# Scratch-tile tags in the Winograd-style cells of the feed-forward input projection, and the slots those cells share with the transposing turns

A Trainium2 kernel in Tile, reviewed for correctness before it was run.

## The reference

~~~python
import jax, jax.numpy as jnp
from jax import lax
import numpy as np
D_MODEL = 2048
BATCH = 1
SEQ = 256
DEPTH = 1
HEAD_DIM = 128
N_HEADS_DSA = 8
N_HEADS_MOBA = 8
KV_LATENT = 256
IDX_HEADS = 16
IDX_DIM = 64
DSA_TOPK_MAX = 256
MOBA_BLOCK = 256
MOBA_TOPK_MAX = 3
N_MEM = 256
N_HEADS_MEM = 4
D_FF = -(-8 * D_MODEL // (3 * 256)) * 256
ATTN_Q_BLOCK = 128
MOBA_Q_BLOCK = 64
DSA_WIDTH = N_HEADS_DSA * HEAD_DIM
MOBA_WIDTH = N_HEADS_MOBA * HEAD_DIM
MEM_WIDTH = N_HEADS_MEM * HEAD_DIM
SPLIT_SIZES = (DSA_WIDTH, KV_LATENT, IDX_HEADS * IDX_DIM, IDX_DIM, IDX_HEADS,
               MOBA_WIDTH, MOBA_WIDTH, MOBA_WIDTH, D_MODEL, D_MODEL)
IN_WIDTH = sum(SPLIT_SIZES)
ALPHA = (2.0 * DEPTH) ** 0.25
BETA = (8.0 * DEPTH) ** -0.25
LN_EPS = 1e-5
kernel_name = 'hybrid_dsa_moba_gated_deepnorm'
def layer_norm(x, g, b):
    xf = x.astype(jnp.float32)
    mu = xf.mean(-1, keepdims=True)
    var = jnp.square(xf - mu).mean(-1, keepdims=True)
    return ((xf - mu) * lax.rsqrt(var + LN_EPS) * g.astype(jnp.float32) + b.astype(jnp.float32)).astype(x.dtype)
def rms_norm(x, g):
    xf = x.astype(jnp.float32)
    return (xf * lax.rsqrt(jnp.mean(xf * xf, -1, keepdims=True) + LN_EPS) * g.astype(jnp.float32)).astype(x.dtype)
def alibi_slopes(n):
    return jnp.asarray([2.0 ** (-8.0 * (i + 1) / n) for i in range(n)], dtype=jnp.float32)
def dsa_attention(q, c_kv, q_idx, k_idx, w_idx, w_uk, w_uv):
    S = q.shape[0]
    topk = min(DSA_TOPK_MAX, S // 4)
    slopes = alibi_slopes(N_HEADS_DSA)
    q_lat = jnp.einsum('shd,hdc->shc', q, w_uk)
    key_pos = jnp.arange(S)
    idx_scale = IDX_DIM ** -0.5
    w_scale = IDX_HEADS ** -0.5
    def block(i):
        t0 = i * ATTN_Q_BLOCK
        qi = lax.dynamic_slice_in_dim(q_idx, t0, ATTN_Q_BLOCK, 0)
        wi = lax.dynamic_slice_in_dim(w_idx, t0, ATTN_Q_BLOCK, 0)
        ql = lax.dynamic_slice_in_dim(q_lat, t0, ATTN_Q_BLOCK, 0)
        qpos = t0 + jnp.arange(ATTN_Q_BLOCK)
        logits = jnp.einsum('thd,sd->ths', qi, k_idx, preferred_element_type=jnp.float32) * idx_scale
        score = jnp.einsum('th,ths->ts', wi.astype(jnp.float32) * w_scale, jax.nn.relu(logits))
        score = jnp.where(key_pos[None, :] <= qpos[:, None], score, -jnp.inf)
        _, sel = lax.top_k(score, topk)
        valid = sel <= qpos[:, None]
        c_sel = c_kv[sel]
        s = jnp.einsum('thc,tkc->thk', ql, c_sel, preferred_element_type=jnp.float32) * (HEAD_DIM ** -0.5)
        dist = (qpos[:, None] - sel).astype(jnp.float32)
        s = s - slopes[None, :, None] * dist[:, None, :]
        s = jnp.where(valid[:, None, :], s, -jnp.inf)
        p = jax.nn.softmax(s, axis=-1).astype(c_kv.dtype)
        return jnp.einsum('thk,tkc->thc', p, c_sel)
    o_lat = lax.map(block, jnp.arange(S // ATTN_Q_BLOCK)).reshape(S, N_HEADS_DSA, KV_LATENT)
    o = jnp.einsum('shc,hcd->shd', o_lat, w_uv)
    return o.reshape(S, DSA_WIDTH)
def moba_attention(q, k, v):
    S, H, Dh = q.shape
    n_blk = -(-S // MOBA_BLOCK)
    pad = n_blk * MOBA_BLOCK - S
    kb = jnp.pad(k, ((0, pad), (0, 0), (0, 0))).reshape(n_blk, MOBA_BLOCK, H, Dh).transpose(2, 0, 1, 3)
    vb = jnp.pad(v, ((0, pad), (0, 0), (0, 0))).reshape(n_blk, MOBA_BLOCK, H, Dh).transpose(2, 0, 1, 3)
    k_mean = kb.astype(jnp.float32).mean(axis=2)
    n_sel = min(MOBA_TOPK_MAX, n_blk - 1)
    n_past = n_sel * MOBA_BLOCK
    slopes = alibi_slopes(H)
    scale = Dh ** -0.5
    offs = jnp.arange(MOBA_BLOCK)
    blk_ids = jnp.arange(n_blk)
    head_ix = jnp.arange(H)[None, :, None]
    def block(i):
        t0 = i * MOBA_Q_BLOCK
        qi = lax.dynamic_slice_in_dim(q, t0, MOBA_Q_BLOCK, 0)
        qpos = t0 + jnp.arange(MOBA_Q_BLOCK)
        own = t0 // MOBA_BLOCK
        k_own = lax.dynamic_index_in_dim(kb, own, axis=1, keepdims=False)
        v_own = lax.dynamic_index_in_dim(vb, own, axis=1, keepdims=False)
        own_pos = own * MOBA_BLOCK + offs
        s_own = jnp.einsum('thd,hkd->thk', qi, k_own, preferred_element_type=jnp.float32) * scale
        s_own = s_own - slopes[None, :, None] * (qpos[:, None] - own_pos[None, :]).astype(jnp.float32)[:, None, :]
        s_own = jnp.where((own_pos[None, :] <= qpos[:, None])[:, None, :], s_own, -jnp.inf)
        if n_sel == 0:
            p = jax.nn.softmax(s_own, axis=-1).astype(v.dtype)
            return jnp.einsum('thk,hkd->thd', p, v_own)
        gate = jnp.einsum('thd,hnd->thn', qi.astype(jnp.float32), k_mean)
        gate = jnp.where(blk_ids[None, None, :] < own, gate, -jnp.inf)
        _, sel = lax.top_k(gate, n_sel)
        k_sel = kb[head_ix, sel]
        v_sel = vb[head_ix, sel].reshape(MOBA_Q_BLOCK, H, n_past, Dh)
        pos_sel = sel[..., None] * MOBA_BLOCK + offs
        s_sel = jnp.einsum('thd,thnkd->thnk', qi, k_sel, preferred_element_type=jnp.float32) * scale
        s_sel = s_sel - slopes[None, :, None, None] * (qpos[:, None, None, None] - pos_sel).astype(jnp.float32)
        s_sel = jnp.where((sel < own)[..., None], s_sel, -jnp.inf).reshape(MOBA_Q_BLOCK, H, n_past)
        s = jnp.concatenate([s_sel, s_own], axis=-1)
        p = jax.nn.softmax(s, axis=-1).astype(v.dtype)
        return (jnp.einsum('thk,thkd->thd', p[..., :n_past], v_sel)
                + jnp.einsum('thk,hkd->thd', p[..., n_past:], v_own))
    o = lax.map(block, jnp.arange(S // MOBA_Q_BLOCK))
    return o.reshape(S, H * Dh)
def hybrid_mixer(x, w_in, b_gate, kv_norm_g, idx_k_norm_g, idx_k_norm_b, w_uk, w_uv, w_o_dsa, w_o_moba, w_out):
    B, S, _ = x.shape
    points = np.cumsum(SPLIT_SIZES)[:-1].tolist()
    proj = x @ w_in
    q_dsa, c_kv, q_idx, k_idx, w_idx, q_m, k_m, v_m, ga, gb = jnp.split(proj, points, axis=-1)
    c_kv = rms_norm(c_kv, kv_norm_g)
    k_idx = layer_norm(k_idx, idx_k_norm_g, idx_k_norm_b)
    q_dsa = q_dsa.reshape(B, S, N_HEADS_DSA, HEAD_DIM)
    q_idx = q_idx.reshape(B, S, IDX_HEADS, IDX_DIM)
    o_a = jax.vmap(dsa_attention, in_axes=(0, 0, 0, 0, 0, None, None))(q_dsa, c_kv, q_idx, k_idx, w_idx, w_uk, w_uv)
    hm = (B, S, N_HEADS_MOBA, HEAD_DIM)
    o_b = jax.vmap(moba_attention)(q_m.reshape(hm), k_m.reshape(hm), v_m.reshape(hm))
    g_a = jax.nn.sigmoid(ga + b_gate[0])
    g_b = jax.nn.sigmoid(gb + b_gate[1])
    merged = g_a * (o_a @ w_o_dsa) + g_b * (o_b @ w_o_moba)
    return merged @ w_out
def mem_cross_attention(x, mem, w_q, w_kv, w_o):
    B, S, _ = x.shape
    q = (x @ w_q).reshape(B, S, N_HEADS_MEM, HEAD_DIM)
    k, v = jnp.split(mem @ w_kv, 2, axis=-1)
    k = k.reshape(B, N_MEM, N_HEADS_MEM, HEAD_DIM)
    v = v.reshape(B, N_MEM, N_HEADS_MEM, HEAD_DIM)
    s = jnp.einsum('bshd,bmhd->bhsm', q, k, preferred_element_type=jnp.float32) * (HEAD_DIM ** -0.5)
    p = jax.nn.softmax(s, axis=-1).astype(x.dtype)
    o = jnp.einsum('bhsm,bmhd->bshd', p, v).reshape(B, S, MEM_WIDTH)
    return o @ w_o
def swiglu(x, w_in, w_out):
    g, u = jnp.split(x @ w_in, 2, axis=-1)
    return (jax.nn.silu(g) * u) @ w_out
def setup_inputs(seed: int = 0) -> dict:
    key = jax.random.key(seed)
    ks = jax.random.split(key, 20)
    f32 = jnp.float32
    def nrm(k, shape, scale):
        return jax.random.normal(k, shape, f32) * scale
    v_off = sum(SPLIT_SIZES[:7])
    col_scale = jnp.ones((IN_WIDTH,), f32).at[v_off:v_off + MOBA_WIDTH].set(BETA)
    kv_scale = jnp.ones((2 * MEM_WIDTH,), f32).at[MEM_WIDTH:].set(BETA)
    return {
        'x': nrm(ks[0], (BATCH, SEQ, D_MODEL), 1.0),
        'mem': nrm(ks[1], (BATCH, N_MEM, D_MODEL), 1.0),
        'w_in': nrm(ks[2], (DEPTH, D_MODEL, IN_WIDTH), D_MODEL ** -0.5) * col_scale,
        'b_gate': nrm(ks[3], (DEPTH, 2, D_MODEL), 0.02),
        'kv_norm_g': 1.0 + nrm(ks[4], (DEPTH, KV_LATENT), 0.02),
        'idx_k_norm_g': 1.0 + nrm(ks[5], (DEPTH, IDX_DIM), 0.02),
        'idx_k_norm_b': nrm(ks[6], (DEPTH, IDX_DIM), 0.02),
        'w_uk': nrm(ks[7], (DEPTH, N_HEADS_DSA, HEAD_DIM, KV_LATENT), HEAD_DIM ** -0.5),
        'w_uv': nrm(ks[8], (DEPTH, N_HEADS_DSA, KV_LATENT, HEAD_DIM), BETA * KV_LATENT ** -0.5),
        'w_o_dsa': nrm(ks[9], (DEPTH, DSA_WIDTH, D_MODEL), BETA * DSA_WIDTH ** -0.5),
        'w_o_moba': nrm(ks[10], (DEPTH, MOBA_WIDTH, D_MODEL), BETA * MOBA_WIDTH ** -0.5),
        'w_out': nrm(ks[11], (DEPTH, D_MODEL, D_MODEL), BETA * D_MODEL ** -0.5),
        'w_q_mem': nrm(ks[12], (DEPTH, D_MODEL, MEM_WIDTH), D_MODEL ** -0.5),
        'w_kv_mem': nrm(ks[13], (DEPTH, D_MODEL, 2 * MEM_WIDTH), D_MODEL ** -0.5) * kv_scale,
        'w_o_mem': nrm(ks[14], (DEPTH, MEM_WIDTH, D_MODEL), BETA * MEM_WIDTH ** -0.5),
        'w_ffn_in': nrm(ks[15], (DEPTH, D_MODEL, 2 * D_FF), BETA * D_MODEL ** -0.5),
        'w_ffn_out': nrm(ks[16], (DEPTH, D_FF, D_MODEL), BETA * D_FF ** -0.5),
        'ln_g': 1.0 + nrm(ks[17], (DEPTH, 3, D_MODEL), 0.02),
        'ln_b': nrm(ks[18], (DEPTH, 3, D_MODEL), 0.02),
    }
def reference(x, mem, w_in, b_gate, kv_norm_g, idx_k_norm_g, idx_k_norm_b, w_uk, w_uv, w_o_dsa, w_o_moba,
              w_out, w_q_mem, w_kv_mem, w_o_mem, w_ffn_in, w_ffn_out, ln_g, ln_b):
    for l in range(DEPTH):
        y = hybrid_mixer(x, w_in[l], b_gate[l], kv_norm_g[l], idx_k_norm_g[l], idx_k_norm_b[l], w_uk[l], w_uv[l],
                         w_o_dsa[l], w_o_moba[l], w_out[l])
        x = layer_norm(ALPHA * x + y, ln_g[l, 0], ln_b[l, 0])
        y = mem_cross_attention(x, mem, w_q_mem[l], w_kv_mem[l], w_o_mem[l])
        x = layer_norm(ALPHA * x + y, ln_g[l, 1], ln_b[l, 1])
        y = swiglu(x, w_ffn_in[l], w_ffn_out[l])
        x = layer_norm(ALPHA * x + y, ln_g[l, 2], ln_b[l, 2])
    return x
_drawn_inputs = setup_inputs
def setup_inputs(seed=0):
    import zlib
    import numpy as np
    out = dict(_drawn_inputs(seed))
    spreads = {}
    factors = {'b_gate': 8.0, 'kv_norm_g': 8.0, 'idx_k_norm_g': 8.0, 'idx_k_norm_b': 8.0}
    for name, (base, spread) in spreads.items():
        noise = np.random.default_rng([zlib.crc32(name.encode()), seed]).standard_normal(out[name].shape)
        drawn = base * np.exp(spread * noise) if base else spread * noise
        out[name] = __import__('jax').numpy.asarray(drawn.astype(out[name].dtype))
    for name, factor in factors.items():
        out[name] = (out[name] * factor).astype(out[name].dtype)
    return out
~~~

## The kernel before

This version deadlocked:

~~~text
DeadlockException: Deadlock detected!
Tile b8_1302_8458 (needed by I-8868, InstActivation from kernel.py::148) is waiting for a slot of tag 'b8' of pool 'big' (bufs=14); all of that tag's slots are held by b8_1022_6803, b8_1078_7134, b8_1134_7465, b8_1190_7796, b8_1246_8127, b8_689_4608, b8_699_4686, b8_901_6015, b8_902_6016, b8_903_6017, b8_904_6018, b8_917_6129, b8_943_6305, b8_966_6472.
Tile raw_1460_9356 (needed by I-9357, InstDMACopy from kernel.py::768) is waiting for a slot of tag 'raw' of pool 'stream' (bufs=5); all of that tag's slots are held by raw_1442_9253, raw_1443_9255, raw_1454_9305, raw_1456_9322, raw_1458_9339.
Tile tr_1446_9261 (needed by I-9262, InstTensorTensor from kernel.py::785) is waiting for a slot of tag 'tr' of pool 'work' (bufs=2); all of that tag's slots are held by tr_1378_8863, tr_1434_9194.
If the tiles on a line above must be live at the same time, raise bufs= for their tag or give some of them another tag.
  line 884, in kernel: nc = program({n: v.shape for n, v in arrays.items()})
  line 878, in program: with tile.TileContext(nc, schedule_with_timeline_sim=True) as tc:
~~~

~~~python
from contextlib import ExitStack, nullcontext
import numpy as np
import concourse.bass as bass
import concourse.tile as tile
from concourse import mybir
from concourse._compat import with_exitstack
from concourse.masks import make_identity
F32 = mybir.dt.float32
F32R = mybir.dt.float32r
AF = mybir.ActivationFunctionType
ALU = mybir.AluOpType
AX = mybir.AxisListType
P = 128
S = 256
NT = S // P
D = 2048
ND = D // P
HD = 128
NH = 8
LAT = 256
IH = 16
IDIM = 64
TOPK = min(256, S // 4)
NMH = 4
DFF = 5632
C_QD, C_KV, C_QI = 0, 1024, 1280
C_KI, C_QM, C_KM, C_VM = 2304, 2384, 3408, 4432
C_GA, C_GB = 5456, 7504
ALPHA = float(2.0 ** 0.25)
EPS = 1e-5
SCALE = float(HD ** -0.5)
BIG = 1e30
TAKEN = -3e38
KC = 2
NTURN = 2
W = 512
class Side:
    def __init__(self):
        self.queue = []
    def add(self, gen):
        self.queue.append(gen)
    def step(self, n=1):
        while n > 0 and self.queue:
            try:
                next(self.queue[0])
                n -= 1
            except StopIteration:
                self.queue.pop(0)
    def finish(self):
        while self.queue:
            self.step(1)
@with_exitstack
def trunk(ctx: ExitStack, tc: tile.TileContext, a, out: bass.AP):
    nc = tc.nc
    const = ctx.enter_context(tc.tile_pool(name="const", bufs=1))
    big = ctx.enter_context(tc.tile_pool(name="big", bufs=14))
    stream = ctx.enter_context(tc.tile_pool(name="stream", bufs=3))
    work = ctx.enter_context(tc.tile_pool(name="work", bufs=2))
    acc = ctx.enter_context(tc.tile_pool(name="acc", bufs=4, space=bass.MemoryType.PSUM))
    aux = ctx.enter_context(tc.tile_pool(name="aux", bufs=4, space=bass.MemoryType.PSUM))
    dram = ctx.enter_context(tc.tile_pool(name="dram", bufs=6, space=bass.MemoryType.DRAM))
    side = Side()
    last = [None]
    lows = []
    later = []
    def flush():
        for g in list(later):
            try:
                next(g)
            except StopIteration:
                later.remove(g)
    count = [0]
    def nm(s):
        count[0] += 1
        return f"{s}_{count[0]}"
    def b8(dtype=F32R):
        return big.tile([P, D], dtype, tag="b8", name=nm("b8"))
    def ps_aux(dtype=F32):
        return aux.tile([P, W], dtype, tag="aux", name=nm("aux"))
    def ps_acc():
        return acc.tile([P, W], F32, tag="acc", name=nm("acc"))
    def stage(dtype=F32):
        return work.tile([P, W], dtype, tag="stage", name=nm("stage"), bufs=4)
    def f(ap):
        return ap.bitcast(F32)
    class Quad:
        def __init__(self, k=4, t=256):
            self.t = b8()
            self.mixed = False
            self.hi = self.t[:, :1024].rearrange("p (k t) -> p k t", k=k)
            self.lo = self.t[:, 1024:].rearrange("p (k t) -> p k t", k=k)
    def split(hi, lo, src, eng=None):
        nc.scalar.activation(hi, src, AF.Copy)
        return (eng or nc.vector).tensor_tensor(lo, src, f(hi), op=ALU.subtract)
    def behind():
        return tc.issue_after(lows[-1].ins) if lows else nullcontext()
    ident = const.tile([P, P], F32, name="ident")
    make_identity(nc, ident)
    identr = const.tile([P, P], F32R, name="identr")
    nc.vector.tensor_copy(identr, ident)
    mhalf = const.tile([P, 1], F32, name="mhalf")
    nc.gpsimd.memset(mhalf, -0.5)
    dist, dsel = [], []
    for tt in range(NT):
        k = P * (tt + 1)
        di = const.tile([P, k], F32, name=f"dist{tt}")
        nc.gpsimd.iota(di, pattern=[[-1, k]], base=tt * P, channel_multiplier=1,
                       allow_small_or_imprecise_dtypes=True)
        nc.gpsimd.affine_select(out=di, in_=di, pattern=[[-1, k]], compare_op=ALU.is_ge, fill=BIG,
                                base=tt * P, channel_multiplier=1)
        dist.append(di)
        dsel.append(const.tile([P, k], F32, name=f"dsel{tt}"))
    def row_of(src, n, name):
        t = const.tile([P, n], F32, name=name)
        nc.sync.dma_start(t, src.partition_broadcast(P))
        return t
    def bias_chunk(src):
        t = work.tile([P, W], F32, tag="bias", name=nm("bias"), bufs=3)
        nc.sync.dma_start(t, src.partition_broadcast(P))
        return t
    def rstd(dst, var, scale):
        nc.gpsimd.tensor_scalar(dst, var, scale, EPS, op0=ALU.mult, op1=ALU.add)
        nc.gpsimd.tensor_tensor(dst, dst, mhalf, op=ALU.pow)
    def to_quad(q, tt, src):
        p = ps_aux()
        for i in range(4):
            nc.tensor.transpose(p[:, i * P:(i + 1) * P], src[:, i * P:(i + 1) * P], ident)
        sl = slice(tt * P, (tt + 1) * P)
        pv = p.rearrange("p (k t) -> p k t", k=4)
        split(q.hi[:, :, sl], q.lo[:, :, sl], pv)
    def later_quad(q, tt, src):
        to_quad(q, tt, src)
        yield
    def turn(q, src, mixed=True):
        q.mixed = mixed
        yield from turned(q.hi, q.lo, src, mixed)
    def turned(hi, lo, src, mixed):
        n = src.shape[0]
        t = work.tile([P, S // 32, P], F32, tag="turn", name=nm("turn"), bufs=NTURN)[:, :n // 32]
        for i in range(4):
            nc.sync.dma_start(t[32 * i:32 * i + 32], src[:, i * P:(i + 1) * P].rearrange("(t i) c -> i t c", i=32))
        yield
        tr = work.tile([P, 4, S], F32, tag="tr", name=nm("tr"))[:, :, :n]
        v = t.rearrange("p t (j k) -> p k t j", k=4) if mixed else t.rearrange("p t (k j) -> p k t j", k=4)
        with behind():
            for i in range(4):
                nc.vector.transpose(tr[:, i, :], v[:, i])
        nc.scalar.activation(hi, tr, AF.Copy)
        yield
        nc.vector.tensor_tensor(lo, tr, f(hi), op=ALU.subtract)
    def spill():
        return dram.tile([S, W], F32, tag="spill", name=nm("spill"))
    def keep(d, tt, src):
        nc.sync.dma_start(d[tt * P:(tt + 1) * P, :], src)
    def chunk_in(pieces, c, n, held=False, mixed=False, fine=None, eng=None):
        raw = stream.tile([P, KC, W], F32, tag="raw", name=nm("raw"), bufs=5)
        at = 0
        for w in pieces:
            m = w.shape[1]
            if mixed:
                g = c * KC // 4
                rows = w[g * W:(g + 1) * W, :].rearrange("(p k) n -> p k n", k=4)[:, c * KC % 4:c * KC % 4 + KC, :]
            else:
                rows = w[c * KC * P:(c + 1) * KC * P, :].rearrange("(k p) n -> p k n", p=P)
            for k in ([slice(i, i + 1) for i in range(KC)] if fine else [slice(0, KC)]):
                last[0] = nc.sync.dma_start(raw[:, k, at:at + m], rows[:, k, :])
                if fine:
                    next(fine, None)
            at += m
        t = b8() if held else stream.tile([P, D], F32R, tag="hl", name=nm("hl"), bufs=4)
        hi, lo = [t[:, i * KC * W:(i + 1) * KC * W].rearrange("p (k n) -> p k n", k=KC) for i in range(2)]
        for k in ([slice(i, i + 1) for i in range(KC)] if fine else [slice(0, KC)]):
            ins = split(hi[:, k, :n], lo[:, k, :n], raw[:, k, :n], eng)
            if eng is None:
                lows.append(ins)
        return hi, lo
    def chunk_mm(o, act, tt, c, kts, n, w):
        hi, lo = w
        sl = slice(tt * P, (tt + 1) * P)
        for kk in range(KC):
            k = c * KC + kk
            q = act[k // 4]
            xh, xl = q.hi[:, k % 4, sl], q.lo[:, k % 4, sl]
            nc.tensor.matmul(o[:, :n], xh, hi[:, kk, :n], start=k == 0, stop=False)
            nc.tensor.matmul(o[:, :n], xh, lo[:, kk, :n], start=False, stop=False)
            nc.tensor.matmul(o[:, :n], xl, hi[:, kk, :n], start=False, stop=k == kts - 1)
    def product(act, pieces, steps=1, before=None, first=None, seq=0, stream_seq=0, done=None):
        n = sum(w.shape[1] for w in pieces)
        kts = pieces[0].shape[0] // P
        nchunk = kts // KC
        out = [ps_acc() for _ in range(NT)]
        for c in range(nchunk - seq):
            w = chunk_in(pieces, c, n, mixed=act[c * KC // 4].mixed, fine=first if c == 0 else None)
            if first is not None and c == 0:
                for _ in first:
                    pass
            if before is not None:
                before(c)
            for tt in range(NT):
                chunk_mm(out[tt], act, tt, c, kts, n, w)
            flush()
            side.step(steps)
        if seq:
            ws = []
            for i, c in enumerate(range(nchunk - seq, nchunk)):
                ws.append(chunk_in(pieces, c, n, held=i >= stream_seq, mixed=act[c * KC // 4].mixed))
                chunk_mm(out[0], act, 0, c, kts, n, ws[-1])
                side.step(steps)
            done(0, out[0])
            for i, c in enumerate(range(nchunk - seq, nchunk)):
                chunk_mm(out[1], act, 1, c, kts, n, ws[i])
                side.step(steps)
            done(1, out[1])
        elif done is not None:
            for tt in range(NT):
                done(tt, out[tt])
        return out
    def mm3(o, lh, ll, rh, rl, start, stop):
        nc.tensor.matmul(o, lh, rh, start=start, stop=False)
        nc.tensor.matmul(o, lh, rl, start=False, stop=False)
        nc.tensor.matmul(o, ll, rh, start=False, stop=stop)
    x, mem = a["x"][0], a["mem"][0]
    w_in = a["w_in"][0]
    xT = [Quad() for _ in range(4)]
    raw0 = stream.tile([P, NT, W], F32, tag="raw", name=nm("raw"), bufs=5)
    nc.sync.dma_start(raw0[:, 0, :], x[:P, :W])
    turns = {}
    def load_x(c, i):
        if c == 0 and i == 0:
            nc.sync.dma_start(raw0[:, 1, :], x[P:2 * P, :W])
            to_quad(xT[0], 0, raw0[:, 0, :])
        elif c == 0:
            to_quad(xT[0], 1, raw0[:, 1, :])
        if c in (1, 4, 7):
            j = (c + 2) // 3
            turns[j] = turn(xT[j], x[:, j * W:(j + 1) * W])
            next(turns[j])
        if c in (3, 6, 9):
            for _ in turns[c // 3]:
                pass
    ukT, uv = [], []
    def latent_weights():
        raw = b8(F32)
        rows = a["w_uk"][0].rearrange("h d c -> (h d) c")
        for i in range(4):
            nc.sync.dma_start(raw[32 * i:32 * i + 32].rearrange("p (t c) -> p t c", c=LAT // 4),
                              rows[:, i * LAT // 4:(i + 1) * LAT // 4].rearrange("(t i) c -> i t c", i=32))
        rawv = b8(F32)
        for cc in range(2):
            nc.sync.dma_start(rawv[:, cc * 1024:(cc + 1) * 1024].rearrange("p (h d) -> p h d", h=NH),
                              a["w_uv"][0].rearrange("h (c k) d -> k c h d", k=2)[cc])
        for _ in range(8):
            yield
        for cc in range(2):
            q = b8()
            tr = work.tile([P, 4, S], F32, tag="tr", name=nm("tr")).rearrange("p k t -> p (k t)")
            v = raw.rearrange("p (t j k) -> p k t j", k=2, j=32)[:, cc]
            with behind():
                for g in range(4):
                    nc.vector.transpose(tr[:, g * S:(g + 1) * S], v[:, g * 8:(g + 1) * 8])
            nc.scalar.activation(q[:, :1024], tr, AF.Copy)
            yield
            with behind():
                nc.vector.tensor_tensor(q[:, 1024:], tr, f(q[:, :1024]), op=ALU.subtract)
            ukT.append(q)
            yield
        for cc in range(2):
            q = b8()
            with behind():
                split(q[:, :1024], q[:, 1024:], rawv[:, cc * 1024:(cc + 1) * 1024])
            uv.append(q)
            yield
    def wide(wsrc, load, tail=2):
        out = [[ps_acc() for _ in range(NT)] for _ in range(2)]
        def mm(g, c, hi, lo):
            x_ = xT[c // 4]
            for tt in range(NT):
                sl = slice(tt * P, (tt + 1) * P)
                mm3(out[g][tt], x_.hi[:, c % 4, sl], x_.lo[:, c % 4, sl], hi[:, g * W:(g + 1) * W],
                    lo[:, g * W:(g + 1) * W], c == 0, c == ND - 1)
        held = []
        for c in range(ND):
            raw = stream.tile([P, 2 * W], F32, tag="raw", name=nm("raw"), bufs=5)
            t = stream.tile([P, D], F32R, tag="hl", name=nm("hl"), bufs=4)
            hi, lo = t[:, :2 * W], t[:, 2 * W:]
            parts = [slice(0, W), slice(W, 2 * W)] if c == 0 else [slice(0, 2 * W)]
            if c and c % 4 == 0:
                xT[c // 4].mixed = True
            for i, cs in enumerate(parts):
                rows = wsrc[c * P:(c + 1) * P, cs]
                if xT[c // 4].mixed:
                    rows = wsrc[c // 4 * W:(c // 4 + 1) * W, cs].rearrange("(p k) n -> p k n", k=4)[:, c % 4, :]
                last[0] = nc.sync.dma_start(raw[:, cs], rows)
                load(c, i)
            for cs in parts:
                lows.append(split(hi[:, cs], lo[:, cs], raw[:, cs]))
            if c < ND - tail:
                for g in range(2):
                    mm(g, c, hi, lo)
            else:
                held.append((c, hi, lo))
        for g in range(2):
            for h in held:
                mm(g, *h)
            yield out[g]
    qi = []
    for ps in wide(w_in[:, C_QI:C_KI], load_x):
        t = b8().rearrange("p (h t) -> p h t", h=8)
        for tt in range(NT):
            sl = slice(tt * P, (tt + 1) * P)
            qs = work.tile([P, 8, 2, IDIM], F32R, tag="tr", name=nm("tr"))
            pv = ps[tt].rearrange("p (h d) -> p h d", h=8)
            split(qs[:, :, 0, :], qs[:, :, 1, :], pv)
            for i in range(2):
                p = ps_aux(F32R)
                for j in range(4):
                    nc.tensor.transpose(p[:, j * P:(j + 1) * P],
                                        qs[:, i * 4 + j, :, :].rearrange("p a b -> p (a b)"), identr)
                pt = f(p).rearrange("p (h t) -> p h t", h=4)
                nc.scalar.activation(t[:, i * 4:i * 4 + 4, sl], pt, AF.Copy)
        qi.append(t)
    side.add(latent_weights())
    kvg = row_of(a["kv_norm_g"][0], LAT, "kvg")
    kig = row_of(a["idx_k_norm_g"][0], IDIM, "kig")
    kib = row_of(a["idx_k_norm_b"][0], IDIM, "kib")
    widx = const.tile([P, NT, IH], F32, name="widx")
    ckv = [stage()[:, :LAT] for _ in range(NT)]
    ckT = const.tile([P, 2, 2, S], F32R, name="ckT")
    kiA = const.tile([P, S], F32R, name="kiA")
    kiB = const.tile([P, S], F32R, name="kiB")
    ps = product(xT, [w_in[:, C_KV:C_QI], w_in[:, C_KI:C_QM]])
    for tt in range(NT):
        sl = slice(tt * P, (tt + 1) * P)
        p = ps[tt]
        junk = stage()
        ssq = work.tile([P, 1], F32, tag="ssq", name=nm("ssq"))
        nc.scalar.activation(junk[:, :LAT], p[:, :LAT], AF.Square, accum_out=ssq)
        r = work.tile([P, 1], F32, tag="rst", name=nm("rst"))
        rstd(r, ssq, 1.0 / LAT)
        nc.vector.scalar_tensor_tensor(ckv[tt], p[:, :LAT], r, kvg, op0=ALU.mult, op1=ALU.mult)
        st = work.tile([P, 6], F32, tag="st1", name=nm("st1"))
        mv = work.tile([P, 2], F32, tag="mv1", name=nm("mv1"))
        nc.vector.bn_stats(st, p[:, LAT:LAT + IDIM])
        nc.vector.bn_aggr(mv, st)
        r2 = work.tile([P, 1], F32, tag="rst2", name=nm("rst2"))
        rstd(r2, mv[:, 1:2], 1.0)
        kn = work.tile([P, IDIM], F32, tag="kn", name=nm("kn"))
        nc.vector.tensor_scalar(kn, p[:, LAT:LAT + IDIM], mv[:, 0:1], r2, op0=ALU.subtract, op1=ALU.mult)
        nc.vector.tensor_tensor(kn, kn, kig, op=ALU.mult)
        nc.vector.tensor_tensor(kn, kn, kib, op=ALU.add)
        nc.scalar.activation(widx[:, tt, :], p[:, LAT + IDIM:LAT + IDIM + IH], AF.Copy, scale=float(IH ** -0.5))
        ks = work.tile([P, 2, 2, IDIM], F32R, tag="ks", name=nm("ks"), bufs=1)
        nc.vector.tensor_copy(ks[:, 0, 0, :], kn)
        nc.vector.tensor_tensor(ks[:, 0, 1, :], kn, f(ks[:, 0, 0, :]), op=ALU.subtract)
        nc.vector.tensor_copy(ks[:, 1, 1, :], f(ks[:, 0, 0, :]))
        nc.vector.tensor_copy(ks[:, 1, 0, :], f(ks[:, 0, 1, :]))
        pk = ps_aux(F32R)
        for i in range(2):
            nc.tensor.transpose(pk[:, i * P:(i + 1) * P], ks[:, i, :, :].rearrange("p a b -> p (a b)"), identr)
        nc.vector.tensor_copy(kiA[:, sl], f(pk[:, 0:P]))
        nc.vector.tensor_copy(kiB[:, sl], f(pk[:, P:2 * P]))
        pc = ps_aux()
        for cc in range(2):
            nc.tensor.transpose(pc[:, cc * P:(cc + 1) * P], ckv[tt].rearrange("p (c k) -> p k c", k=2)[:, cc], ident)
        split(ckT[:, 0, :, sl], ckT[:, 1, :, sl], pc[:, :2 * P].rearrange("p (c t) -> p c t", c=2))
    khT, vh = [], []
    def latent_heads():
        for g in range(2):
            q = Quad()
            for i in range(2):
                p = ps_aux()
                for j in range(2):
                    h = g * 4 + i * 2 + j
                    for cc in range(2):
                        w = ukT[cc]
                        mm3(p[:, j * S:(j + 1) * S], w[:, h * P:(h + 1) * P], w[:, 1024 + h * P:1024 + (h + 1) * P],
                            ckT[:, 0, cc, :], ckT[:, 1, cc, :], cc == 0, cc == 1)
                pv = p.rearrange("p (k t) -> p k t", k=2)
                split(q.hi[:, 2 * i:2 * i + 2, :], q.lo[:, 2 * i:2 * i + 2, :], pv)
                yield
            khT.append(q)
        for g in range(2):
            q = Quad(k=2)
            for kt in range(NT):
                sl = slice(kt * P, (kt + 1) * P)
                p = ps_aux()
                for cc in range(2):
                    w = uv[cc]
                    mm3(p, ckT[:, 0, cc, sl], ckT[:, 1, cc, sl], w[:, g * W:(g + 1) * W],
                        w[:, 1024 + g * W:1024 + (g + 1) * W], cc == 0, cc == 1)
                split(q.hi[:, kt, :], q.lo[:, kt, :], p)
                yield
            vh.append(q)
    side.add(latent_heads())
    def heads(act, col, wsrc, steps=1, near=False):
        ps = product(act, [wsrc[:, col:col + W]], steps)
        q = Quad()
        d = None if near else spill()
        for tt in range(NT):
            s = stage()
            if near:
                nc.scalar.activation(s, ps[tt], AF.Copy)
                later.append(later_quad(q, tt, s))
            else:
                nc.scalar.activation(s.rearrange("p (a h j) -> p a h j", a=4, h=4),
                                     ps[tt].rearrange("p (h a j) -> p a h j", a=4, h=4), AF.Copy)
                keep(d, tt, s)
        if not near:
            later.append(turn(q, d, False))
        return q
    def attention(q, kT, v, bias, slopes, oT, causal):
        width = 384 if causal else 512
        PT = [b8()[:, :4 * width].rearrange("p (h t) -> p h t", h=4) for _ in range(2)]
        ss = []
        for tt in range(NT):
            sl = slice(tt * P, (tt + 1) * P)
            nk = P * (tt + 1) if causal else S
            per = W // nk
            s = work.tile([P, 4, S], F32, tag="s", name=nm("s"))[:, :, :nk]
            mx = work.tile([P, 4], F32, tag="mx", name=nm("mx"), bufs=4)
            sm = work.tile([P, 4], F32, tag="sm", name=nm("sm"), bufs=4)
            ss.append((s, mx, sm, nk))
            for b in range(4 // per):
                p = ps_aux()
                for j in range(per):
                    h = b * per + j
                    mm3(p[:, j * nk:(j + 1) * nk], q.hi[:, h, sl], q.lo[:, h, sl],
                        kT.hi[:, h, :nk], kT.lo[:, h, :nk], True, True)
                if bias is not None:
                    for j in range(per):
                        h = b * per + j
                        nc.vector.scalar_tensor_tensor(s[:, h, :], bias[tt], -slopes[h] / SCALE,
                                                       p[:, j * nk:(j + 1) * nk], op0=ALU.mult, op1=ALU.add)
                else:
                    nc.scalar.activation(s[:, b * per:(b + 1) * per, :],
                                         p.rearrange("p (h k) -> p h k", h=per), AF.Copy)
                yield
        for s, mx, sm, nk in ss:
            nc.vector.tensor_reduce(mx, s, axis=AX.X, op=ALU.max)
            nc.gpsimd.tensor_scalar(mx, mx, -SCALE, None, op0=ALU.mult)
        yield
        for s, mx, sm, nk in ss:
            for h in range(4):
                nc.scalar.activation(s[:, h, :], s[:, h, :], AF.Exp, bias=mx[:, h:h + 1], scale=SCALE,
                                     accum_out=sm[:, h:h + 1])
            nc.vector.reciprocal(sm, sm)
            yield
            if not causal:
                for h in range(4):
                    nc.vector.tensor_scalar(s[:, h, :], s[:, h, :], sm[:, h:h + 1], None, op0=ALU.mult)
        if causal:
            ds = [spill() for _ in range(NT)]
            for tt, (s, mx, sm, nk) in enumerate(ss):
                for kt in range(nk // P):
                    st = stage()
                    for h in range(4):
                        nc.vector.tensor_scalar(st.rearrange("p (a h j) -> p h a j", a=4, h=4)[:, h],
                                                s[:, h, kt * P:(kt + 1) * P].rearrange("p (a j) -> p a j", a=4),
                                                sm[:, h:h + 1], None, op0=ALU.mult)
                    keep(ds[kt], tt, st)
                    yield
            yield
            yield
            for kt in range(NT):
                sl = slice(kt * S, kt * S + S - kt * P)
                yield from turned(PT[0][:, :, sl], PT[1][:, :, sl], ds[kt][kt * P:], False)
                yield
        else:
            yield
            yield
        for tt, (s, mx, sm, nk) in enumerate([] if causal else ss):
            nkt = nk // P
            for b in range(nkt):
                p = ps_aux()
                hs = 4 // nkt
                for j in range(hs):
                    for kt in range(nkt):
                        o = (j * nkt + kt) * P
                        nc.tensor.transpose(p[:, o:o + P], s[:, b * hs + j, kt * P:(kt + 1) * P], ident)
                for kt in range(nkt):
                    pv = p.rearrange("p (h k t) -> p h k t", h=hs, k=nkt)[:, :, kt, :]
                    dst = [x[:, b * hs:(b + 1) * hs, kt * S + tt * P:kt * S + (tt + 1) * P] for x in PT]
                    split(dst[0], dst[1], pv)
                yield
        if causal:
            v = v[0]
            for b in range(2):
                p = ps_aux()
                for j in range(2):
                    h = b * 2 + j
                    o = p[:, j * S:(j + 1) * S]
                    hs = slice(h * HD, (h + 1) * HD)
                    mm3(o, v.hi[:, 0, hs], v.lo[:, 0, hs], PT[0][:, h, 0:S], PT[1][:, h, 0:S], True, False)
                    mm3(o[:, P:], v.hi[:, 1, hs], v.lo[:, 1, hs], PT[0][:, h, S:], PT[1][:, h, S:], False, True)
                split(oT.hi[:, 2 * b:2 * b + 2, :], oT.lo[:, 2 * b:2 * b + 2, :],
                      p.rearrange("p (h t) -> p h t", h=2))
                yield
            return
        ps = [ps_aux() for _ in range(4)]
        for kt in range(NT):
            while len(v) <= kt:
                yield
            ts = slice(kt * S, (kt + 1) * S)
            for h in range(4):
                hs = slice(h * HD, (h + 1) * HD)
                mm3(ps[h][:, :S], v[kt].hi[:, kt, hs], v[kt].lo[:, kt, hs], PT[0][:, h, ts], PT[1][:, h, ts],
                    kt == 0, kt == 1)
            yield
        for h in range(4):
            split(oT.hi[:, h, :], oT.lo[:, h, :], ps[h][:, :S])
    SLOPES = [2.0 ** (-8.0 * (i + 1) / NH) for i in range(NH)]
    qd = [None, None]
    oTa = [None, None]
    def dsa():
        for tt in range(NT):
            nk = P * (tt + 1)
            per = W // nk
            sl = slice(tt * P, (tt + 1) * P)
            sc = work.tile([P, S], F32, tag="score", name=nm("score"), bufs=1)[:, :nk]
            for b in range(IH // per):
                p = ps_aux()
                for j in range(per):
                    h = b * per + j
                    lhsT = qi[h // 8][:, h % 8, sl]
                    o = p[:, j * nk:(j + 1) * nk]
                    nc.tensor.matmul(o, lhsT, kiA[:, :nk], start=True, stop=False)
                    nc.tensor.matmul(o, lhsT, kiB[:, :nk], start=False, stop=True)
                r = stage()
                nc.scalar.activation(r, p, AF.Relu, scale=float(IDIM ** -0.5))
                for j in range(per):
                    h = b * per + j
                    w = widx[:, tt, h:h + 1]
                    rj = r[:, j * nk:(j + 1) * nk]
                    if h == 0:
                        nc.vector.tensor_scalar(sc, rj, w, None, op0=ALU.mult)
                    else:
                        nc.vector.scalar_tensor_tensor(sc, rj, w, sc, op0=ALU.mult, op1=ALU.add)
                yield
            nc.gpsimd.affine_select(out=sc, in_=sc, pattern=[[-1, nk]], compare_op=ALU.is_ge, fill=-BIG,
                                    base=tt * P, channel_multiplier=1)
            m8 = work.tile([P, 8], F32, tag="m8", name=nm("m8"))
            for _ in range(TOPK // 8):
                nc.vector.max(m8, sc)
                nc.vector.match_replace(sc, m8, sc, TAKEN)
                yield
            nc.vector.tensor_scalar(sc, sc, -2e38, BIG, op0=ALU.is_gt, op1=ALU.mult)
            nc.vector.tensor_tensor(dsel[tt], sc, dist[tt], op=ALU.max)
            yield
        for g in range(2):
            oTa[g] = Quad()
            yield from attention(qd[g], khT[g], [vh[g]], dsel, SLOPES[4 * g:4 * g + 4], oTa[g], True)
    for g in range(2):
        qd[g] = heads(xT, C_QD + g * W, w_in)
    side.finish()
    side.add(dsa())
    ma = [b8(F32) for _ in range(NT)]
    for j in range(4):
        bias = bias_chunk(a["b_gate"][0][0, j * W:(j + 1) * W])
        ps = product(xT, [w_in[:, C_GA + j * W:C_GA + (j + 1) * W]], 2)
        for tt in range(NT):
            nc.vector.tensor_tensor(ma[tt][:, j * W:(j + 1) * W], ps[tt], bias, op=ALU.add)
    oTb = [None, None]
    def moba(g, q, k, v):
        oTb[g] = Quad()
        yield from attention(q, k, [v], dist, SLOPES[4 * g:4 * g + 4], oTb[g], True)
    def values(act, col, wsrc, steps=1):
        ps = product(act, [wsrc[:, col:col + W]], steps)
        q = Quad(k=2)
        for tt in range(NT):
            split(q.hi[:, tt, :], q.lo[:, tt, :], ps[tt])
        return q
    for g in range(2):
        qm = heads(xT, C_QM + g * W, w_in, 2)
        km = heads(xT, C_KM + g * W, w_in, 2)
        vm = values(xT, C_VM + g * W, w_in, 2)
        side.add(moba(g, qm, km, vm))
        if g == 0:
            pass
    while oTa[1] is None or any(gen.__name__ == "dsa" for gen in side.queue):
        side.step(1)
    for tt in range(NT):
        nc.scalar.activation(ma[tt], ma[tt], AF.Sigmoid)
    for j in range(4):
        cs = slice(j * W, (j + 1) * W)
        ps = product(oTa, [a["w_o_dsa"][0][:, cs]], 2)
        for tt in range(NT):
            nc.vector.tensor_tensor(ma[tt][:, cs], ma[tt][:, cs], ps[tt], op=ALU.mult)
    mT = []
    for j in range(4):
        cs = slice(j * W, (j + 1) * W)
        bias = bias_chunk(a["b_gate"][0][1, cs])
        pg = product(xT, [w_in[:, C_GB + j * W:C_GB + (j + 1) * W]], 2)
        gb = []
        for tt in range(NT):
            g = stage()
            nc.vector.tensor_tensor(g, pg[tt], bias, op=ALU.add)
            gb.append(g)
        side.finish()
        for g in gb:
            nc.scalar.activation(g, g, AF.Sigmoid)
        ps = product(oTb, [a["w_o_moba"][0][:, cs]], 2)
        q = Quad()
        d = spill()
        for tt in range(NT):
            g = gb[tt]
            nc.vector.tensor_tensor(g, g, ps[tt], op=ALU.mult)
            nc.vector.tensor_tensor(g, g, ma[tt][:, cs], op=ALU.add)
            keep(d, tt, g)
        later.append(turn(q, d))
        q.mixed = True
        mT.append(q)
    tok = []
    def load_row(dst, src):
        for i in range(2):
            cs = slice(i * D // 2, (i + 1) * D // 2)
            with tc.issue_after(last[0].ins):
                nc.sync.dma_start(dst[:, cs], src[:, cs])
            yield
            yield
    def load_tok():
        for tt in range(NT):
            tok.append(b8(F32))
            yield from load_row(tok[tt], x[tt * P:(tt + 1) * P, :])
    class Norm:
        def __init__(self, i):
            self.i = i
            self.rows = []
            self.stats = [work.tile([P, 4, 6], F32, tag="lnst", name=nm("lnst")) for _ in range(NT)]
            self.quads = None
        def load(self):
            for src in (a["ln_g"], a["ln_b"]):
                self.rows.append(b8(F32))
                yield from load_row(self.rows[-1], src[0][self.i].partition_broadcast(P))
        def add(self, tt, j, p):
            cs = slice(j * W, (j + 1) * W)
            nc.vector.scalar_tensor_tensor(tok[tt][:, cs], tok[tt][:, cs], ALPHA, p, op0=ALU.mult, op1=ALU.add)
            nc.vector.bn_stats(self.stats[tt][:, j, :], tok[tt][:, cs])
        def scales(self, tt):
            mv = work.tile([P, 2], F32, tag="lnmv", name=nm("lnmv"))
            nc.vector.bn_aggr(mv, self.stats[tt])
            r = work.tile([P, 1], F32, tag="lnr", name=nm("lnr"))
            rstd(r, mv[:, 1:2], 1.0)
            return mv[:, 0:1], r
        def blocks(self, todo, sc):
            prev = None
            def op(tt, j, scalar, row, op0, op1):
                nonlocal prev
                t = tok[tt][:, j * W:(j + 1) * W]
                with tc.issue_after(prev.ins) if prev is not None else nullcontext():
                    prev = nc.vector.scalar_tensor_tensor(t, t, scalar, self.rows[row][:, j * W:(j + 1) * W],
                                                          op0=op0, op1=op1)
            for i in range(len(todo) + 2):
                if i >= 2:
                    tt, j = todo[i - 2]
                    op(tt, j, sc[tt][1], 1, ALU.mult, ALU.add)
                if i < len(todo):
                    tt, j = todo[i]
                    op(tt, j, sc[tt][0], 0, ALU.subtract, ALU.mult)
                if i >= 2:
                    yield todo[i - 2]
        def run(self, tts, lag):
            if self.quads is None:
                self.quads = [Quad() for _ in range(4)]
            sc = {tt: self.scales(tt) for tt in tts}
            done = []
            for tt, j in self.blocks([(tt, j) for j in range(4) for tt in tts], sc):
                done.append((tt, j))
                if len(done) > lag:
                    tt, j = done[-1 - lag]
                    to_quad(self.quads[j], tt, tok[tt][:, j * W:(j + 1) * W])
                yield
            for tt, j in done[-lag:]:
                to_quad(self.quads[j], tt, tok[tt][:, j * W:(j + 1) * W])
                yield
        def finish(self, tt):
            sc = {tt: self.scales(tt)}
            for tt, j in self.blocks([(tt, j) for j in range(4)], sc):
                cs = slice(j * W, (j + 1) * W)
                nc.sync.dma_start(out[0, tt * P:(tt + 1) * P, cs], tok[tt][:, cs])
    mem_quads = []
    def load_mem():
        for j in range(4):
            q = Quad()
            with tc.issue_after(last[0].ins):
                g = turn(q, mem[:, j * W:(j + 1) * W])
                next(g)
            mem_quads.append(q)
            yield
            for _ in g:
                yield
            yield
    n1 = Norm(0)
    side.add(load_tok())
    side.add(n1.load())
    for j in range(4):
        cs = slice(j * W, (j + 1) * W)
        ps = product(mT, [a["w_out"][0][:, cs]])
        for tt in range(NT):
            n1.add(tt, j, ps[tt])
        if j == 1:
            side.add(load_mem())
    side.finish()
    w_kv = a["w_kv_mem"][0]
    side.add(n1.run(range(NT), 4))
    side.step(2)
    kc = heads(mem_quads, 0, w_kv, 2)
    side.finish()
    x1T = n1.quads
    n2 = Norm(1)
    side.add(n2.load())
    qc = heads(x1T, 0, a["w_q_mem"][0], near=True)
    oTc = Quad()
    vcs = []
    side.add(attention(qc, kc, vcs, None, None, oTc, False))
    vc = Quad(k=2)
    def add_values(tt, p):
        split(vc.hi[:, tt, :], vc.lo[:, tt, :], p)
        vcs.append(vc)
    product(mem_quads, [w_kv[:, NMH * HD:]], 2, seq=2, stream_seq=2, done=add_values)
    wo = a["w_o_mem"][0]
    ws = {}
    def wo_chunk(j, c):
        if (j, c) not in ws:
            ws[j, c] = chunk_in([wo[:, j * W:(j + 1) * W]], c, W, held=True)
        return ws[j, c]
    for i in range(2):
        wo_chunk(i // 2, i % 2)
    side.finish()
    for tt in range(NT):
        for j in range(4):
            p = ps_acc()
            kts = NMH * HD // P
            for c in range(kts // KC):
                chunk_mm(p, [oTc], tt, c, kts, W, wo_chunk(j, c))
            n2.add(tt, j, p)
            side.step(2)
        side.finish()
        side.add(n2.run([tt], 4))
        side.step(1)
    x2T = n2.quads
    FAST = (0, 1)
    ORDER = (0, 2, 3, 1, 4, 5, 6, 7)
    def fast_acts():
        q = Quad()
        for t, c in enumerate(FAST):
            st = stage()
            a11, a12 = [tok[0][:, (2 * c + i) * P:(2 * c + i + 1) * P] for i in range(2)]
            a21, a22 = [tok[1][:, (2 * c + i) * P:(2 * c + i + 1) * P] for i in range(2)]
            s1, s2, s3, s4 = [st[:, i * P:(i + 1) * P] for i in range(4)]
            nc.vector.tensor_tensor(s1, a21, a22, op=ALU.add)
            nc.vector.tensor_tensor(s2, s1, a11, op=ALU.subtract)
            nc.vector.tensor_tensor(s3, a11, a21, op=ALU.subtract)
            nc.vector.tensor_tensor(s4, a12, s2, op=ALU.subtract)
            to_quad(q, t, st)
        return q
    class Banks:
        def __init__(self, last_cell):
            self.t, self.begun = {}, set()
            self.last_cell = last_cell
        def mm(self, name, x, w, stop=False):
            if name not in self.t:
                self.t[name] = ps_acc() if name[0] == "x" else ps_aux()
            (xh, xl), (wh, wl) = x, w
            mm3(self.t[name], xh, xl, wh, wl, name not in self.begun, stop)
            self.begun.add(name)
    def load_chunk(w, c, mixed=False):
        raw = stream.tile([P, KC, W], F32, tag="raw", name=nm("raw"), bufs=5)
        last[0] = nc.sync.dma_start(raw, w[c * KC * P:(c + 1) * KC * P, :].rearrange("(k p) n -> p k n", p=P))
        return raw
    def hl_tile():
        t = stream.tile([P, D], F32R, tag="hl", name=nm("hl"), bufs=4)
        return [t[:, i * KC * W:(i + 1) * KC * W].rearrange("p (k n) -> p k n", k=KC) for i in range(2)]
    def act_of(q, k, tt):
        sl = slice(tt * P, (tt + 1) * P)
        return q.hi[:, k, sl], q.lo[:, k, sl]
    def fast_cell(bk, act, sq, t, c, ws, stop):
        q, k = act[c * KC // 4], c * KC % 4
        a11, a12, a22 = act_of(q, k, 0), act_of(q, k + 1, 0), act_of(q, k + 1, 1)
        s1, s2, s3, s4 = [act_of(sq, i, t) for i in range(4)]
        r0, r1 = [load_chunk(w, c) for w in ws]
        ha, la = hl_tile()
        lows.append(split(ha, la, r0))
        hb, lb = hl_tile()
        tb = work.tile([P, 2, W], F32, tag="tr", name=nm("tr"))
        nc.vector.tensor_tensor(tb[:, 0], r1[:, 0], r0[:, 0], op=ALU.subtract)
        nc.vector.tensor_tensor(tb[:, 1], r1[:, 1], r1[:, 0], op=ALU.subtract)
        hc, lc = hl_tile()
        tcs = work.tile([P, 2, W], F32, tag="s", name=nm("s"))
        nc.vector.tensor_tensor(tcs[:, 0], r1[:, 1], tb[:, 0], op=ALU.subtract)
        nc.vector.tensor_tensor(tcs[:, 1], r0[:, 1], tcs[:, 0], op=ALU.subtract)
        b22 = work.tile([P, 2, W], F32R, tag="s", name=nm("s"))
        split(b22[:, 0], b22[:, 1], r1[:, 1])
        split(hb, lb, tb)
        lows.append(split(hc, lc, tcs))
        bk.mm("m1", a11, (ha[:, 0], la[:, 0]), stop)
        bk.mm("m5", s1, (hb[:, 0], lb[:, 0]), stop)
        bk.mm("m7", s3, (hb[:, 1], lb[:, 1]), stop)
        bk.mm("m6", s2, (hc[:, 0], lc[:, 0]), stop)
        bk.mm("x11", a12, (ha[:, 1], la[:, 1]))
        bk.mm("x12", s4, (b22[:, 0], b22[:, 1]))
        bk.mm("x21", a22, (hc[:, 1], lc[:, 1]))
    def plain_cell(bk, act, c, ws, stop):
        q, k = act[c * KC // 4], c * KC % 4
        for n, w in enumerate(ws):
            raw = load_chunk(w, c)
            hi, lo = hl_tile()
            lows.append(split(hi, lo, raw))
            for tt in range(NT):
                for kk in range(KC):
                    bk.mm(f"x{tt + 1}{n + 1}", act_of(q, k + kk, tt), (hi[:, kk], lo[:, kk]), stop and kk == KC - 1)
            flush()
            side.step(1)
    def sums(bk):
        m = bk.t
        c11, c12, c21, c22 = [stage() for _ in range(4)]
        nc.scalar.activation(c11, m["m1"], AF.Copy)
        nc.vector.tensor_tensor(c12, c11, m["m6"], op=ALU.add)
        nc.vector.tensor_tensor(c21, c12, m["m7"], op=ALU.add)
        nc.vector.tensor_tensor(c12, c12, m["m5"], op=ALU.add)
        nc.vector.tensor_tensor(c22, c21, m["m5"], op=ALU.add)
        return c11, c12, c21, c22
    hT = []
    wf = a["w_ffn_in"][0]
    sq = None
    for j in range(DFF // W):
        gs = []
        def gate(tt, p):
            g = stage()
            nc.scalar.activation(g, p, AF.Silu)
            gs.append(g)
        q = Quad()
        d = spill()
        if j == 0:
            product(x2T, [wf[:, j * W:(j + 1) * W]], seq=8, stream_seq=3, done=gate)
            side.finish()
            sq = fast_acts()
            pu = product(x2T, [wf[:, DFF + j * W:DFF + (j + 1) * W]])
            for tt in range(NT):
                nc.vector.tensor_tensor(gs[tt], gs[tt], pu[tt], op=ALU.mult)
                keep(d, tt, gs[tt])
        else:
            ws = [wf[:, j * W:(j + 1) * W], wf[:, DFF + j * W:DFF + (j + 1) * W]]
            bk = Banks(None)
            for i, c in enumerate(ORDER):
                if c in FAST:
                    fast_cell(bk, x2T, sq, FAST.index(c), c, ws, c == FAST[-1])
                    flush()
                    side.step(1)
                    if c == FAST[-1]:
                        cs = sums(bk)
                else:
                    plain_cell(bk, x2T, c, ws, i == len(ORDER) - 1)
            for tt in range(NT):
                g, u = cs[2 * tt:2 * tt + 2]
                nc.vector.tensor_tensor(g, g, bk.t[f"x{tt + 1}1"], op=ALU.add)
                nc.scalar.activation(g, g, AF.Silu)
                nc.vector.tensor_tensor(u, u, bk.t[f"x{tt + 1}2"], op=ALU.add)
                nc.vector.tensor_tensor(g, g, u, op=ALU.mult)
                keep(d, tt, g)
        later.append(turn(q, d))
        q.mixed = True
        hT.append(q)
    n3 = Norm(2)
    side.add(n3.load())
    for j in range(4):
        def finish(tt, p):
            n3.add(tt, j, p)
            if j == 3:
                n3.finish(tt)
        product(hT, [a["w_ffn_out"][0][:, j * W:(j + 1) * W]], seq=8 if j == 3 else 0, stream_seq=3, done=finish)
_INS = ["x", "mem", "w_in", "b_gate", "kv_norm_g", "idx_k_norm_g", "idx_k_norm_b", "w_uk", "w_uv", "w_o_dsa",
        "w_o_moba", "w_out", "w_q_mem", "w_kv_mem", "w_o_mem", "w_ffn_in", "w_ffn_out", "ln_g", "ln_b"]
def program(shapes):
    import concourse.bacc as bacc
    nc = bacc.Bacc("TRN2", target_bir_lowering=False, num_devices=1, dynamic_dma_scratch_size=2048)
    a = {n: nc.dram_tensor(f"in_{n}", s, F32, kind="ExternalInput").ap() for n, s in shapes.items()}
    out = nc.dram_tensor("out_0", (1, S, D), F32, kind="ExternalOutput").ap()
    with tile.TileContext(nc, schedule_with_timeline_sim=True) as tc:
        trunk(tc, a, out)
    return nc
def kernel(**inputs):
    from concourse.bass_utils import run_bass_kernel_spmd
    arrays = {n: np.ascontiguousarray(inputs[n]) for n in _INS}
    nc = program({n: v.shape for n, v in arrays.items()})
    r = run_bass_kernel_spmd(nc, [{f"in_{n}": v for n, v in arrays.items()}], core_ids=[0])
    return r.results[0]["out_0"]
~~~

## The change

The feed-forward input product computes two of its eight K chunks with a seven-product Winograd scheme over gate and up weights. The weight differences `tb` of each such cell used to share tag `tr` with the turns that bring the hidden activations back in transposed form. The change gives `tb` its own two-slot tag `tw`. A cell can then go on while turned activations wait for a `b8` slot, and weight preparation stays double-buffered.

~~~diff
--- before.py
+++ after.py
@@ -780,9 +780,9 @@
         r0, r1 = [load_chunk(w, c) for w in ws]
         ha, la = hl_tile()
         lows.append(split(ha, la, r0))
         hb, lb = hl_tile()
-        tb = work.tile([P, 2, W], F32, tag="tr", name=nm("tr"))
+        tb = work.tile([P, 2, W], F32, tag="tw", name=nm("tw"), bufs=2)
         nc.vector.tensor_tensor(tb[:, 0], r1[:, 0], r0[:, 0], op=ALU.subtract)
         nc.vector.tensor_tensor(tb[:, 1], r1[:, 1], r1[:, 0], op=ALU.subtract)
         hc, lc = hl_tile()
         tcs = work.tile([P, 2, W], F32, tag="s", name=nm("s"))
~~~

## The check

The check is the build for the chip, then a run in the instruction-level simulator with its race detector on. The run must end, and the outputs must be finite and agree with the reference within bounds. The ways it can end:

A. it passes
B. a data race: two accesses to the same memory (SBUF, PSUM or DRAM) that nothing orders, a PSUM bank conflict among them
C. a semaphore race: a wait that different increments can meet, or an increment or clear that is not ordered with a wait and can change what the wait sees
D. deadlock or hang: instructions wait on each other for ever, whether the build finds the cycle, the simulator stops, or the run times out
E. NaN or inf turns up in an output or on the way
F. wrong values: finite, but they differ from the reference by more than the check allows
G. a read of memory that was never written or still holds another tile's data, or an access out of bounds
H. the build refuses the kernel: no space, an operand or instruction that the hardware rules do not allow, or a check of the builder such as low-precision accumulation
I. the chip stops the program with an error

## The review, before the run

**The old cycle.** The names in the message grow by 56 per FFN trip. `b8_966` is `hT[1]`, `b8_1246` is `hT[6]`, and `b8_1302` is `hT[7]`. The 14 holders are `tok` (2), `x2T` (4), `sq` (1) and `hT[0..6]` (7). `hT[7]` and `hT[8]` each sit in a `tr` slot, waiting to run `nc.scalar.activation(hi, tr, AF.Copy)`. `tr_1446` is `tb` of the second fast cell at j=9. It needed a third slot, and `x2T` could not retire without it.

**Does the new tag break that cycle?** Yes. `tb` no longer depends on `tr`.
- At j=10 the `hT[9]` turn holds one `turn` tile and waits for `tr`. Nothing in the cells needs `turn` or `tr`.
- `sq` retires after cell c=1, and the `x2T` quads retire through j=10. That frees five `b8` slots for `hT[7..10]` and the first `n3` row.
- In code order `hT[10]` is first written at chunk 1 of the output product, before the second `n3` row at chunk 4. That row can wait for `hT[0]` to retire at j=3.
- At that point five held chunks also fit: 14 − 2 `tok` − 2 rows − 4 `hT` leaves 6.

**Other slots in the cells.** These are safe.
- `tw` takes one tile per fast cell and is read by `split(hb, lb, tb)`.
- `s` takes `tcs` and `b22`, two slots per cell.
- `hl` takes 3 of 4, and `stage` takes 4 of 4 in `sums`, freed at the end of the trip.
- PSUM has four `x` banks in `acc` and four `m` banks in `aux`. Turns use neither.

**SBUF space.** This deserves the least trust. A new tag adds its own slots: `[P, 2, W]` in F32 is 4096 bytes, times `bufs=2`, so 8192 bytes per partition. All pools stay open for the whole kernel. Bytes per partition:
- `const`: about 11,936 (`ckT` 4096, `dist` and `dsel` 3072, identities 1024, `kiA`/`kiB` 2048, `kvg` 1024, the rest small).
- `big`: 14 × 8192 = 114,688.
- `stream`: `raw` 5 × 4096 plus `hl` 4 × 8192 = 53,248.
- `work` before the change: `stage` 8192, `bias` 6144, `turn` 8192, `tr` 8192, `s` 8192, `ks` 1024, `score` 1024, `kn` 512, small statistics about 960; 42,432 in all.

The total before is 222,304. The Trainium skill, page "SBUF — State Buffer", gives 224 KiB, or 229,376 bytes, of active memory per partition on trn2. `dynamic_dma_scratch_size=2048` presumably takes 2048 of it and leaves 227,328. The old version then fits with 5,024 to spare.

With `tw` the total is 230,496. That is about 3.1 KiB over the budget and 1,120 bytes over the whole partition with no scratch at all. Dropping all padding of the tiny tiles saves under 500 bytes, which does not close the gap. One `tw` slot would fit; two do not. The `tr` tag cannot shrink, because the turns and `qs` still use it with two slots.

**Numerics.** `tb` holds b12−b11 and b22−b12. `tcs` holds b22−t1 and b21−t2. The additive use of `x21` matches the sign of the second. `sums` builds u2, u3, u2+m5 and u3+m5 in a safe order. Chunk layout is unmixed on both operands. The retag changes no value.

**Races and uninitialised reads.** Both halves of `tb` are written before the split reads them. Dependencies follow the tile, so the tag change removes no ordering that the data of `tb` needs.

Chances: A 6%, B 1%, C 0.5%, D 6%, E 0.5%, F 1.5%, G 0.5%, H 83.5%, I 0.5%.

Forecast: H

## The result

The version was refused by the build.

~~~text
ValueError: Not enough space for pool "work" with 49.4375 kb per partition, max_allocated=0 in MemoryType.SB. There was 46.1875 kb per partition left
  Pool allocated at kernel.py:58
  line 884, in kernel: nc = program({n: v.shape for n, v in arrays.items()})
  line 879, in program: trunk(tc, a, out)
~~~

## The repair

A later version passed the same check. Against the failing version:

~~~diff
--- before.py
+++ after.py
@@ -781,7 +781,7 @@
         ha, la = hl_tile()
         lows.append(split(ha, la, r0))
         hb, lb = hl_tile()
-        tb = work.tile([P, 2, W], F32, tag="tw", name=nm("tw"), bufs=2)
+        tb = work.tile([P, 2, W], F32, tag="tw", name=nm("tw"), bufs=1)
         nc.vector.tensor_tensor(tb[:, 0], r1[:, 0], r0[:, 0], op=ALU.subtract)
         nc.vector.tensor_tensor(tb[:, 1], r1[:, 1], r1[:, 0], op=ALU.subtract)
         hc, lc = hl_tile()
~~~

## Why

The fault is one of space. The change moved `tb` out of tag `tr` with this line:

`tb = work.tile([P, 2, W], F32, tag="tw", name=nm("tw"), bufs=2)`

Without `offset=`, a tag's slots belong to that tag alone. `tr` keeps its two slots, since the turns and `qs` still use it, and pool `work` gains two more. Each `tw` slot is 2 × 512 × 4 = 4096 bytes per partition, so the tag costs 8192 bytes.

**The arithmetic of pool `work`, in bytes per partition:**
- `stage` 4 × 2048 = 8192, and `bias` 3 × 2048 = 6144.
- `turn`, `tr` and `s`: 2 × 4096 = 8192 each.
- `ks` 1024, `score` 1024, `kn` 512.
- Small statistics, each slot padded to a multiple of 32 bytes: 960.

That makes 42,432 before the change, or 41.4375 KiB. With `tw` it is 50,624, which is exactly the 49.4375 KiB of the message. The message leaves 46.1875 KiB, or 47,296 bytes, so the pool is 3328 bytes too large. The earlier version had 4864 bytes to spare, which is room for one 4096-byte slot and not for two.

**Order of events.** The refusal comes from line 879, inside the call of `trunk`. The earlier deadlock was reported at line 878, the `with tile.TileContext` line, where scheduling is done on exit. This version was therefore refused before any scheduling, and its run says nothing about the deadlock.

**Why `tb` had to leave `tr`.** In the earlier version two turns held both `tr` slots. By the spacing of 56 in the tile names, `tr_1378` and `tr_1434` are the turns of `hT[7]` and `hT[8]`. They come before `tr_1446`, which is `tb` of the second fast cell at j=9.

The turn of `hT[7]` waited for a `b8` slot. Among the holders were `x2T` and `sq`, which cannot retire until the later cells run. Those cells stood behind the waiting `tb`, and that closed the circle.

**The repair.** Its only change is `bufs=2` to `bufs=1` on the same line. `tw` then costs 4096 bytes and the pool 46,528 bytes, or 45.4375 KiB, with 768 bytes left. This removes the overrun itself and does not merely silence the check.

The separation of `tb` from `tr` stays, and the repaired version passed the build and the simulator. One slot is therefore enough, and the circle through `tr` is gone. In code order the next fast cell's `tb` follows the previous cell's `split(hb, lb, tb)`, the last reader of the slot. The price is that those differences wait for that split. Its cost in time is not shown.

**Not settled.** Counting `const`, `big` and `stream` as 11,936, 114,688 and 53,248 bytes, and taking 2048 for the scratch out of 224 KiB, leaves 47,456 bytes. The tool reports 47,296. What takes the other 160 bytes is not shown, and it does not change the verdict. Whether two `tw` slots with less elsewhere would also pass is not run.

## On a chip

The build refuses the kernel, so nothing reaches a chip. The limit is a real one: by the count above the four SBUF pools need 230,496 bytes per partition, more than the 224 KiB (229,376) that the Trainium skill's "SBUF — State Buffer" page gives as active on trn2, and the page calls the space above that an unbacked address hole. What an access there would do is not shown.

## The review in hindsight

The review chose H and named the cause. The deciding step was to price the new tag, "4096 bytes, times `bufs=2`, so 8192 bytes per partition", and to add it to a full count of the pools. Its 42,432 bytes for `work` plus 8192 is the tool's 49.4375 KiB to the byte. Its overrun of "about 3.1 KiB" is 160 bytes below the tool's 3.25 KiB; what takes those 160 bytes is not shown.

"One `tw` slot would fit; two do not" is what the repair did. Its reading that the new tag breaks the old cycle is borne out by the repaired version, though with one slot rather than two.

One claim went further than the evidence: "The `tr` tag cannot shrink, because the turns and `qs` still use it with two slots". That two slots are in use does not show that two are needed, and no run settles it.

## What to carry to other kernels

When a tile gets a tag of its own to break a slot deadlock, price the new tag: bytes per partition times `bufs`, added to the pool, since the old tag keeps its slots. Sum every open pool against the partition's active space less reserves before choosing `bufs`. When space is tight, ask whether one slot is enough; here separating the tags with a single slot passed. Here the refusal for space came before scheduling, so it neither confirmed nor refuted the deadlock cure.
